# A change to a kernel

A Trainium2 kernel in raw Bass for eight cores. Each change is traced through the code before it is run; then its result is given, and at the end why.

## The inputs

From the reference program:

~~~python
D_MODEL = 1024
BATCH = 8
SEQ = 2048
DEPTH = 1
N_MEM = 256
CONV_DIM = 512
CONV_WIDTH = 31
N_HEADS = 8
N_KV_HEADS = 2
HEAD_DIM = 64
WINDOW = 128
BLOCK = 128
N_MEM_HEADS = 4
MEM_HEAD_DIM = 128
N_BUCKETS = 32
MAX_DISTANCE = 128
N_BRANCHES = 3
D_FF = int(math.ceil(8 * D_MODEL / 3 / 256)) * 256
DEEPNORM_ALPHA = (2 * DEPTH) ** 0.25
DEEPNORM_BETA = (8 * DEPTH) ** -0.25
LN_EPS = 1e-5
NEG_INF = -1e30
ATTN_Q_DIM = N_HEADS * HEAD_DIM
KV_DIM = N_KV_HEADS * HEAD_DIM
MEM_DIM = N_MEM_HEADS * MEM_HEAD_DIM
IN_WIDTHS = (2 * CONV_DIM, ATTN_Q_DIM, KV_DIM, KV_DIM, MEM_DIM, N_BRANCHES * D_MODEL)
IN_DIM = sum(IN_WIDTHS)
kernel_name = "hybrid_conv_window_gqa_memory_encoder"
def setup_inputs(seed: int = 0) -> dict:
    key = jax.random.key(seed)
    ks = jax.random.split(key, 24)
    f32 = jnp.float32
    L = DEPTH
    def nrm(k, shape, scale):
        return jax.random.normal(k, shape, f32) * scale
    beta = DEEPNORM_BETA
    return {
        "x": nrm(ks[0], (BATCH, SEQ, D_MODEL), 1.0),
        "mem": nrm(ks[1], (BATCH, N_MEM, D_MODEL), 1.0),
        "rel_bias": nrm(ks[2], (N_BUCKETS, N_HEADS), 0.5),
        "w_in": nrm(ks[3], (L, D_MODEL, IN_DIM), D_MODEL ** -0.5),
        "b_gate": nrm(ks[4], (L, N_BRANCHES * D_MODEL), 0.1),
        "conv_dw_w": nrm(ks[5], (L, CONV_WIDTH, CONV_DIM), CONV_WIDTH ** -0.5),
        "conv_dw_b": nrm(ks[6], (L, CONV_DIM), 0.02),
        "conv_ln_g": 1.0 + nrm(ks[7], (L, CONV_DIM), 0.02),
        "conv_ln_b": nrm(ks[8], (L, CONV_DIM), 0.02),
        "w_conv_out": nrm(ks[9], (L, CONV_DIM, D_MODEL), beta * CONV_DIM ** -0.5),
        "attn_sink": nrm(ks[10], (L, N_HEADS), 0.5),
        "w_attn_out": nrm(ks[11], (L, ATTN_Q_DIM, D_MODEL), beta * ATTN_Q_DIM ** -0.5),
        "w_mem_kv": nrm(ks[12], (L, D_MODEL, 2 * MEM_DIM), D_MODEL ** -0.5),
        "w_mem_out": nrm(ks[13], (L, MEM_DIM, D_MODEL), beta * MEM_DIM ** -0.5),
        "w_o": nrm(ks[14], (L, D_MODEL, D_MODEL), beta * D_MODEL ** -0.5),
        "ln1_g": 1.0 + nrm(ks[15], (L, D_MODEL), 0.02),
        "ln1_b": nrm(ks[16], (L, D_MODEL), 0.02),
        "w_ffn_in": nrm(ks[17], (L, D_MODEL, 2 * D_FF), D_MODEL ** -0.5),
        "w_ffn_out": nrm(ks[18], (L, D_FF, D_MODEL), beta * D_FF ** -0.5),
        "ln2_g": 1.0 + nrm(ks[19], (L, D_MODEL), 0.02),
        "ln2_b": nrm(ks[20], (L, D_MODEL), 0.02),
    }
~~~

## The kernel

This version passes the check below. Parts that the changes do not touch are left out, as marked.

~~~python
import math
import numpy as np
import concourse.bass as bass
import concourse.mybir as mybir
from concourse.bass_utils import run_bass_kernel_spmd
F32 = mybir.dt.float32
BF16 = mybir.dt.bfloat16
ALU = mybir.AluOpType
AF = mybir.ActivationFunctionType
D = 1024
T = 2048
NMEM = 256
IN_DIM = 5376
DFF = 2816
ALPHA = 2.0 ** 0.25
LN_EPS = 1e-5
KB = 1024
def _flat(deps):
    out = []
    for d in deps:
        if d is None:
            continue
        if isinstance(d, list):
            out.extend(_flat(d))
        elif isinstance(d, tuple) and len(d) > 0 and (d[0] == "E" or not isinstance(d[0], (tuple, list))):
            out.append(d)
        else:
            out.extend(_flat(d))
    return out
class Eng:
    def __init__(self, nc, eng, name, plan):
        self.nc, self.eng, self.name = nc, eng, name
        self.sem = nc.alloc_semaphore("sem_" + name)
        self.v = 0
        self.real = 0
        self.vmap = {}
        self.seen = {}
        self.plan = plan
        self.needed = set()
    def wait(self, deps):
        for tok in _flat(deps):
            if tok[0] == "E":
                _, src, v = tok
                k = id(src)
                if self.seen.get(k, 0) >= v:
                    continue
                self.seen[k] = v
                src.needed.add(v)
                if self.plan is not None:
                    self.eng.wait_ge(src.sem, src.vmap[v])
            else:
                sem, val = tok
                k = id(sem)
                if self.seen.get(k, 0) >= val:
                    continue
                self.eng.wait_ge(sem, val)
                self.seen[k] = val
    def run(self, fn, deps=(), inc=True):
        self.wait(deps)
        ins = fn()
        if inc:
            self.v += 1
            if self.plan is None or self.v in self.plan[self.name]:
                ins.then_inc(self.sem, 1)
                self.real += 1
                self.vmap[self.v] = self.real
            return ("E", self, self.v)
        return None
    def tok(self):
        return ("E", self, self.v)
class Slot:
    def __init__(self, nc, name):
        self.sem = nc.alloc_semaphore("dq_" + name)
        self.count = 0
    def tok(self):
        return (self.sem, self.count)
ORDER = (
    "wawawaawwawaaaawaawawwtamwawamtwwcmwaawuamcwtwcwawcmawcmmamcwawawcautwccamcuaacutwtwawmacmamwuwac"
    "cwcacwamccawwatwctwwacaagwaucwwacccaogmaggggcmoagacawgmccamtamgagcwoumcucwwcatwumcgacaawgcwmcaucc"
    "awkwacatmacaaakwwaawacctcwkwcacmctwacckaawaamwamcwkaummuaccmacktuawaamwacckcaaaawkaacatwbmauwmaam"
    "taauauaaaaaaaa"
)
def build_nc():
    plan = _build(None)[1]
    return _build(plan)[0]
def _build(plan):
    nc = bass.Bass("TRN2", target_bir_lowering=False)
    def din(name, shape):
        return nc.dram_tensor(name, list(shape), F32, kind="ExternalInput").ap()
    x_d = din("x", [T, D])
    xt_d = din("xt", [128, 4, 8, 512])
    memt_d = din("memt", [128, 8, NMEM])
    rbp_d = din("rbp", [32, 8])
    sinkp_d = din("sinkp", [1, 8])
    onehot_d = din("onehot", [32, 512])
    relvalid_d = din("relvalid", [1, 512])
    bgate_d = din("bgate", [128, 24])
    dwsc_d = din("dwsc", [128, 128])
    cvec_d = din("cvec", [128, 12])
    w_glu_d = din("w_glu", [128, 4, 2, 8, 128])
    w_q_d = din("w_q", [128, 8, 512])
    w_kv_d = din("w_kv", [128, 8, 256])
    w_qm_d = din("w_qm", [128, 8, 512])
    w_mkv_d = din("w_mkv", [128, 2, 8, 512])
    w_g_d = din("w_g", [128, 4, 3, 8, 256])
    w_out_d = din("w_out", [128, 4, 3, 4, 256])
    w_o_d = din("w_o", [128, 8, D])
    w_f1_d = din("w_f1", [22, 128, 4, 4, 128])
# ... lines 109 to 111 left out
    out_d = nc.dram_tensor("out", [T, D], F32, kind="ExternalOutput").ap()
    gexp_d = nc.dram_tensor("gexp_scratch", [8, 512], BF16, kind="Internal")
    u_d = nc.dram_tensor("u_scratch", [128, 4, T + 48], BF16, kind="Internal")
    w1b_d = nc.dram_tensor("w1_bf16_cache", [22, 128, 4, 4, 128], BF16, kind="Internal").ap()
    y_d = nc.dram_tensor("y_scratch", [T, D], F32, kind="Internal").ap()
    pe = Eng(nc, nc.tensor, "pe", plan)
    act = Eng(nc, nc.scalar, "act", plan)
    dve = Eng(nc, nc.vector, "dve", plan)
    pool = Eng(nc, nc.gpsimd, "pool", plan)
    sp = Eng(nc, nc.sync, "sp", plan)
    engines = [pe, act, dve, pool, sp]
    _slot_n = [0]
    def new_slot(name="s"):
        _slot_n[0] += 1
        return Slot(nc, f"{name}{_slot_n[0]}")
    def dma(e, out, in_, slot, deps=()):
        e.wait(deps)
        e.eng.dma_start(out=out, in_=in_).then_inc(slot.sem, 16)
        slot.count += 16
        return slot.tok()
    ARENA = nc.alloc_sbuf_tensor("arena", [128, int(203.75 * KB) // 2], BF16)
    def V(kb, shape, dt=BF16, p0=0):
# ... lines 134 to 146 left out
    ident_bf = nc.alloc_sbuf_tensor("ident_bf", [128, 128], BF16)
    ident_f = nc.alloc_sbuf_tensor("ident_f", [128, 128], F32)
    ones_bf = nc.alloc_sbuf_tensor("ones_bf", [128, 128], BF16)
    bgate = nc.alloc_sbuf_tensor("bgate_sb", [128, 24], F32)
    dwsc = nc.alloc_sbuf_tensor("dwsc_sb", [128, 128], F32)
    ident4 = nc.alloc_sbuf_tensor("ident4", [128, 32], F32)
    cvec = nc.alloc_sbuf_tensor("cvec_sb", [128, 12], F32)
    esink8 = nc.alloc_sbuf_tensor("esink8", [128, 8], F32)
    rb33 = nc.alloc_sbuf_tensor("rb33", [32, 8], F32)
    stt = nc.alloc_sbuf_tensor("stt", [128, 4, 4], F32)
    mvt = nc.alloc_sbuf_tensor("mvt", [128, 4, 4], F32)
    hsum = nc.alloc_sbuf_tensor("hsum", [128, 2, 16], F32)
    eps_t = nc.alloc_sbuf_tensor("eps_t", [128, 3], F32)
    rs16 = nc.alloc_sbuf_tensor("rs16", [128, 32], F32)
    dnt = nc.alloc_sbuf_tensor("dnt", [128, 2, 8], F32)
    rdt = nc.alloc_sbuf_tensor("rdt", [128, 2, 8], F32)
    cst_s = nc.alloc_sbuf_tensor("cst_s", [128, 4, 8], F32)
    ps = nc.alloc_psum_tensor("ps", [128, 8, 512], F32)
    psb = ps[:].bitcast(BF16)
    class Banks:
        def __init__(self):
            self.free = [[] for _ in range(8)]
            self.busy = [False] * 8
            self.split = True
            self.pairs = [0, 2]
            self.singles = [4, 5, 6, 7]
            self.ptr = 0
        def _take(self, b, n):
            deps = []
            for i in range(n):
                assert not self.busy[b + i]
                self.busy[b + i] = True
                deps += self.free[b + i]
                self.free[b + i] = []
            return b, deps
        def alloc(self, n=1):
            if self.split:
                return self._take((self.pairs if n == 2 else self.singles).pop(0), n)
            if n == 2 and self.ptr % 2:
                self.ptr = (self.ptr + 1) % 8
            b = self.ptr
            self.ptr = (self.ptr + n) % 8
            return self._take(b, n)
        def release(self, b, tok, n=1):
            for i in range(n):
                self.free[b + i].append(tok)
                self.busy[b + i] = False
            if self.split:
                (self.pairs if n == 2 else self.singles).append(b)
        def merge(self):
            assert not any(self.busy)
            self.split = False
    banks = Banks()
    def bank2(b):
        return ps[:, b:b + 2, :].rearrange("p a b -> p (a b)")
    def mm(out, lhsT, rhs, start, stop, deps=(), inc=False, onto=False):
        return pe.run(lambda: nc.tensor.matmul(out, lhsT, rhs, start=start, stop=stop, skip_group_check=onto), deps, inc)
    xT = V(0, [128, 4, 8, 512])
# ... lines 205 to 208 left out
    UW = T + 48
# ... lines 210 to 228 left out
    sp3 = nc.alloc_sbuf_tensor("sp3", [128, 4, 6], BF16)
    row6 = nc.alloc_sbuf_tensor("row6", [6, 512], BF16)
    msk = nc.alloc_sbuf_tensor("msk", [6, 2, 128], BF16)
# ... lines 232 to 246 left out
    t_small = dma(sp, esink8[:], sinkp_d.partition_broadcast(128).rearrange("p a b -> p (a b)"), s_small)
    def load(out, in_, deps=(), e=None, name="ld"):
        return dma(e or pool, out, in_, new_slot(name), deps)
    t_glu, t_xt = {}, [[None] * 2 for _ in range(4)]
    def load_glu(c, half=None):
        for i in ((1, 0) if half is None else (half,)):
            t_glu[c, i] = load(wglu[:, c, i], w_glu_d[:, c, i])
    def load_xt(k):
        for h in range(2):
            t_xt[k][h] = load(xT[:, k, 4 * h:4 * h + 4, :], xt_d[:, k, 4 * h:4 * h + 4, :])
# ... lines 257 to 269 left out
    t_eps = pool.run(lambda: nc.gpsimd.memset(eps_t[:, 1:2], 4.0 * LN_EPS))
# ... lines 271 to 292 left out
    def later(n, fn):
        due.append([n, fn])
    def tick():
        ready = []
        for d in due:
            d[0] -= 1
            if d[0] <= 0:
                ready.append(d)
        for d in ready:
            due.remove(d)
        for d in ready:
            d[1]()
    def evac(dst, src, deps):
        ev["i"] += 1
        if ev["i"] % 3:
            return act.run(lambda: nc.scalar.copy(dst, src), deps)
        return dve.run(lambda: nc.vector.tensor_copy(dst, src), deps)
    def group8(lhs, rhs, k, deps, out=None):
        b, dd = banks.alloc(1)
        for kc in range(8):
            tk = mm(ps[:, b, :], lhs(kc), rhs(kc), kc == 0, kc == 7,
                    [dd, deps, t_xt[k][0]] if kc == 0 else [t_xt[k][kc // 4]], inc=(kc == 7))
        return b, tk
# ... lines 316 to 319 left out
    def g_gate(k, c):
        b, tk = group8(lambda kc: wglu[:, c, 1, kc, :], lambda kc: xT[:, k, kc, :], k, [t_glu[c, 1]])
        r = gst["i"] % 3
        gst["i"] += 1
        assert th_free[r] is not None
        t = act.run(lambda: nc.scalar.activation(th2[r], ps[:, b, :], AF.Tanh, scale=0.5), [tk, th_free[r]])
        th_free[r] = None
        banks.release(b, t)
        gpend[k, c] = (r, t)
    def g_a(k, c):
        b, tk = group8(lambda kc: wglu[:, c, 0, kc, :], lambda kc: xT[:, k, kc, :], k, [t_glu[c, 0]])
        r, t = gpend.pop((k, c))
        t_u[k, c] = dve.run(lambda: nc.vector.scalar_tensor_tensor(
            out=U0[:, c, 32 + k * 512:32 + (k + 1) * 512], in0=th2[r], scalar=1.0, in1=ps[:, b, :],
            op0=ALU.add, op1=ALU.mult), [tk, t])
        banks.release(b, t_u[k, c])
        th_free[r] = [t_u[k, c]]
        u_store(k, c)
        uq_pump()
    def p_q(k, h):
        b, tk = group8(lambda kc: wq[:, kc, h * 128:(h + 1) * 128], lambda kc: xT[:, k, kc, :], k, [t_wq])
        t_q[k, h] = evac(qT[:, h, k * 512:(k + 1) * 512], ps[:, b, :], [tk])
        banks.release(b, t_q[k, h])
    def p_k(k):
        b, tk = group8(lambda kc: wkv[:, kc, 0:128], lambda kc: xT[:, k, kc, :], k, [t_wkv])
        t_k[k] = evac(kT[:, k * 512:(k + 1) * 512], ps[:, b, :], [tk])
        banks.release(b, t_k[k])
    def p_v(k):
        b, dd = banks.alloc(1)
        for i4 in range(4):
            for kc in range(8):
                tk = mm(ps[:, b, i4 * 128:(i4 + 1) * 128], xT[:, k, kc, i4 * 128:(i4 + 1) * 128],
                        wkv[:, kc, 128:256], kc == 0, kc == 7,
                        [dd, t_wkv, t_xt[k]] if (i4 == 0 and kc == 0) else (), inc=(i4 == 3 and kc == 7))
        t_v[k] = evac(vaug[:, 4 * k:4 * k + 4, :, 0:64], ps[:, b, :].rearrange("p (t g c) -> p t g c", t=4, g=2), [tk])
        banks.release(b, t_v[k])
    def p_qm(k, h):
        b, tk = group8(lambda kc: wqm[:, kc, h * 128:(h + 1) * 128], lambda kc: xT[:, k, kc, :], k, [t_wqm])
        t_qm[k, h] = evac(qmT[:, h, k * 512:(k + 1) * 512], ps[:, b, :], [tk])
        banks.release(b, t_qm[k, h])
    t_mk, t_mv = {}, {}
    wm_done = [None]
    def p_mk(h):
        b, dd = banks.alloc(1)
        for kc in range(8):
            tk = mm(ps[:, b, 0:256], wmk[:, 0, kc, h * 128:(h + 1) * 128], memT[:, kc, :],
                    kc == 0, kc == 7, [dd, t_wmk[0], t_memt] if kc == 0 else (), inc=(kc == 7))
        t_mk[h] = evac(kmT[:, h, :], ps[:, b, 0:256], [tk])
        banks.release(b, t_mk[h])
    def p_mv(mc):
        b, dd = banks.alloc(1)
        for kc in range(8):
            tk = mm(ps[:, b, :], memT[:, kc, mc * 128:(mc + 1) * 128], wmk[:, 1, kc, :],
                    kc == 0, kc == 7, [dd, t_wmk[1], t_memt] if kc == 0 else (), inc=(kc == 7))
        t_mv[mc] = evac(vm129[:, mc, :, 0:128], ps[:, b, :].rearrange("p (a b) -> p a b", a=4), [tk])
        banks.release(b, t_mv[mc])
        wm_done[0] = tk
    btab = {}
    I32 = mybir.dt.int32
    def rsqrt(v, y, tmp, dep):
        t = dve.run(lambda: nc.vector.tensor_scalar(
            out=y.bitcast(I32), in0=v.bitcast(I32), scalar1=-0.5, scalar2=1597463007.0,
            op0=ALU.mult, op1=ALU.add), [dep])
        for _ in range(3):
            t = dve.run(lambda: nc.vector.tensor_tensor(out=tmp, in0=y, in1=y, op=ALU.mult), [t])
            t = dve.run(lambda: nc.vector.scalar_tensor_tensor(
                out=tmp, in0=tmp, scalar=-0.5, in1=v, op0=ALU.mult, op1=ALU.mult), [t])
            t = dve.run(lambda: nc.vector.scalar_tensor_tensor(
                out=y, in0=tmp, scalar=1.5, in1=y, op0=ALU.add, op1=ALU.mult), [t])
        return t
    def setup_bias():
        b, dd = banks.alloc(1)
        t_g = mm(ps[0:8, b, :], rb33[:], oh, True, True, [t_rb, dd], inc=True)
        t_b0 = act.run(lambda: nc.scalar.activation(ge, ps[0:8, b, :], AF.Exp), [t_g])
        banks.release(b, t_b0)
        t_b1 = dve.run(lambda: nc.vector.tensor_tensor(out=geb, in0=ge, in1=rv, op=ALU.mult), [t_b0, t_small])
        btab["st"] = load(gexp_d.ap(), geb, [t_b1], sp)
        btab["rev"] = load(Brev, bass.AP(gexp_d, 0, [[1, 128], [512, 8], [1, 384]]), [btab["st"]])
    def setup_cw():
        id4b = bass.AP(ident4, 0, [[ident4[:].ap[0][0], 128], [0, 32], [1, 32]])
        for c in range(4):
            dwb = bass.AP(dwsc, dwsc[:, c * 32:c * 32 + 1].offset, [[dwsc[:].ap[0][0], 128], [1, 32], [0, 32]])
            btab["cw"] = dve.run(lambda: nc.vector.tensor_tensor(out=cw[:, c, :, :], in0=id4b, in1=dwb, op=ALU.mult),
                                 [t_small, t_id4])
    def setup_rev():
        for kb in range(3):
            src = bass.AP(Brev.tensor, Brev[:, 0, kb * 128 + 127:kb * 128 + 128].offset,
                          [[Brev.ap[0][0], 128], [384, 8], [-1, 128]])
            btab["t"] = dve.run(lambda: nc.vector.tensor_copy(expB[:, kb, :, :], src), [btab["rev"]])
# ... lines 409 to 415 left out
    def u_store(k, c):
        lo = 512 * k + (32 if k else 0)
        hi = 512 * k + (544 if k < 3 else UW - 512 * 3)
        ud_tok[k, c] = dma(sp, u_d.ap()[:, c, lo:hi], U0[:, c, lo:hi], ud_slot[4 * k + c], [t_u[k, c], t_pads])
    def uq_load(i):
        if i < 16:
            uq_pend.append(i)
            uq_pump()
    def uq_pump():
        while uq_pend:
            k, c = cunits[uq_pend[0]]
            if (min(k + 1, 3), c) not in t_u:
                return
            uq_issue(uq_pend.pop(0))
    def uq_issue(i):
        k, c = cunits[i]
        r3 = i % 3
        deps = [uq_free[r3], btab["st"], btab["cw"]] + [ud_tok[kk, c] for kk in range(max(k - 1, 0), min(k + 2, 4))]
        for r in range(4):
            lo = 32 + 512 * k - 15 + r
            src = bass.AP(u_d, c * UW + lo, [[4 * UW, 32], [32 * 4 * UW, 4], [1, 540]])
            uq_tok[i] = dma(sp, UQr[r3][32 * r:32 * r + 32, :, 0:540], src, uq_slot[r3], deps)
    cst = {"cv": [[], [], [], []], "h": [[], [], [], []], "q": [[], [], [], []], "tr": [], "row": [], "bfree": [], "sp": []}
    t_sT = {}
    def conv_steps(k):
        steps = []
        S = {}
# ... lines 443 to 458 left out
            def hcopy():
                S["h", c] = dve.run(lambda: nc.vector.tensor_copy(cvh[c], cvs[c]), [S["cv", c], cst["h"][c]])
# ... lines 461 to 494 left out
        def tr():
            b, dd = banks.alloc(1)
            for blk in range(4):
                t_t = pe.run(lambda: nc.tensor.transpose(psb[0:6, b, blk * 128:(blk + 1) * 128], sp3[:, blk, :], ident_bf[:]),
                             [S["sp"], dd, t_ident] if blk == 0 else (), inc=(blk == 3))
            cst["tr"] = [t_t]
            S["row"] = dve.run(lambda: nc.vector.tensor_copy(row6[:], psb[0:6, b, 0:512]), [t_t, cst["row"]])
            banks.release(b, S["row"])
        def bcast():
            b, dd = banks.alloc(2)
            for i in range(2):
                t_m = mm(ps[:, b + i, :], msk[:, i, :], row6[:], True, True, [S["row"], dd, t_msk], inc=(i == 1))
            cst["row"] = [t_m]
            S["bc"] = act.run(lambda: nc.scalar.copy(mrb.rearrange("p s t -> p (s t)"), bank2(b)), [t_m, cst["bfree"]])
            banks.release(b, S["bc"], 2)
        def z0(i):
            S["z0", i] = dve.run(lambda: nc.vector.tensor_tensor(out=cvs[i], in0=cvs[i], in1=meanb, op=ALU.subtract),
                                 [S["bc"], S["h", i]])
# ... lines 513 to 524 left out
                def fin_s():
                    t_sT[k, c] = dve.run(lambda: nc.vector.scalar_tensor_tensor(
                        out=U0[:, c, 512 * k:512 * k + 512], in0=th2[r], scalar=1.0, in1=cvs[c],
                        op0=ALU.add, op1=ALU.mult), [t_z2])
                    th_free[r] = [t_sT[k, c]]
                    cst["cv"][c] = [t_sT[k, c]]
# ... lines 531 to 550 left out
    def w_S(n, kb):
# ... lines 552 to 564 left out
        banks.release(b, t_p, 2)
        def mult():
            t_b = dve.run(lambda: nc.vector.tensor_tensor(
                out=flat, in0=flat, in1=expB[:, kb, :, :].rearrange("p a b -> p (a b)"), op=ALU.mult), [t_p])
            wst.setdefault(("S", n), []).append((kblk, rp, t_b))
# ... lines 570 to 612 left out
        def s0():
            w_S(n, 0)
        def s1():
            w_S(n, 1)
        def v():
            if 1 <= n <= 16:
                w_V(n - 1)
        def s2():
            w_S(n, 2)
# ... lines 622 to 630 left out
    def m_S(u):
        tt, h = munits[u]
        r = u % 2
        b, dd = banks.alloc(2)
        for mc in range(2):
            tk = mm(ps[:, b + mc, :], kmT[:, h, mc * 128:(mc + 1) * 128], qmT[:, h, tt * 512:(tt + 1) * 512],
                    True, True, [dd, t_mk[h], t_qm[tt, h]] if mc == 0 else (), inc=(mc == 1))
        mst["S", u] = act.run(lambda: nc.scalar.activation(
            PTm[r].rearrange("p a b -> p (a b)"), bank2(b), AF.Exp, scale=scale_m), [tk, PTm_free[r]])
        banks.release(b, mst["S", u], 2)
    def m_V(u):
# ... lines 642 to 644 left out
        assert om_free[r] is not None
        b, dd = banks.alloc(2)
        for tbl in range(4):
            for mc in range(2):
                tk = mm(ps[:, b + tbl // 2, (tbl % 2) * 256:(tbl % 2) * 256 + 129],
                        PTm[r][:, mc, tbl * 128:(tbl + 1) * 128], vm129[:, mc, h, :], mc == 0, mc == 1,
                        [t_e, dd, t_mv[0], t_mv[1], t_vm1] if (tbl == 0 and mc == 0) else (), inc=(tbl == 3 and mc == 1))
        PTm_free[r] = [tk]
        dn = mdn[:, r, :]
# ... lines 654 to 660 left out
        t_o = dve.run(lambda: nc.vector.tensor_tensor(
            out=omtm[r].rearrange("p (a b) c -> p a b c", a=2), in0=num, in1=rd_b, op=ALU.mult), [t_rc, om_free[r]])
        banks.release(b, t_o, 2)
        mst["V", u] = t_o
        om_free[r] = None
    def m_T(u):
        tt, h = munits[u]
        r = u % 2
        t_o = mst.pop(("V", u))
        b, dd = banks.alloc(1)
        for tbl in range(4):
            t_tr = pe.run(lambda: nc.tensor.transpose(
                psb[:, b, tbl * 128:(tbl + 1) * 128], omtm[r][:, tbl, :], ident_bf[:]),
                [t_o, dd, t_ident] if tbl == 0 else (), inc=(tbl == 3))
        om_free[r] = [t_tr]
        t_omT[u] = evac(qmT[:, h, tt * 512:(tt + 1) * 512], psb[:, b, 0:512], [t_tr])
        banks.release(b, t_omT[u])
    mdn = nc.alloc_sbuf_tensor("mdn", [128, 2, 4], F32)
    def m_steps(u):
        def s():
            if u < 16:
                m_S(u)
        def v():
            if 1 <= u <= 16:
                m_V(u - 1)
        return ([(1.0, s)] if u < 16 else []) + ([(1.0, v)] if u else [])
    merged = [V(54, [128, 2, T]), V(116.5, [128, 2, T]), V(124.5, [128, 2, T]), V(132.5, [128, 2, T])]
    wgs = [V(32, [128, 3, 8, 256]), V(175.75, [128, 3, 8, 256])]
    wos = [V(48, [128, 3, 4, 256]), V(187.75, [128, 3, 4, 256])]
    gb = [V(44 + 2 * i, [128, 512], F32) for i in range(2)] + [V(62 + 2 * i, [128, 512], F32) for i in range(3)]
    gb_free = [[] for _ in range(5)]
    t_wg, t_wo_ = {}, {}
    c_state = {"i": 0}
    t_mg = {}
    w1c = {"j": 0}
    w1_raw = {}
    def load_wg(dp, deps):
        r = dp % 2
        for b in range(3):
            t_wg[dp, b] = load(wgs[r][:, b], w_g_d[:, dp, b], deps)
    def load_wos(dp, deps):
        t_wo_[dp] = load(wos[dp % 2], w_out_d[:, dp], deps)
    def cache_w1(n):
        j0 = w1c["j"]
        w1c["j"] = min(22, j0 + n)
        t = load(w1b_d[j0:w1c["j"]], w_f1_d[j0:w1c["j"]], [pe.tok()])
        for j in range(j0, w1c["j"]):
            w1_raw[j] = t
    def fold(buf, dep):
        G = buf.rearrange("p s k c -> p s (k c)")
        t1 = dve.run(lambda: nc.vector.tensor_tensor(out=G[:, 4:6, :], in0=G[:, 1:3, :], in1=G[:, 0:2, :], op=ALU.subtract), [dep])
        t2 = dve.run(lambda: nc.vector.tensor_tensor(out=G[:, 6, :], in0=G[:, 2, :], in1=G[:, 4, :], op=ALU.subtract), [t1])
        return dve.run(lambda: nc.vector.tensor_tensor(out=G[:, 1, :], in0=G[:, 3, :], in1=G[:, 6, :], op=ALU.subtract), [t2])
    def c_gate(dp, tt, dci, b):
        dc = 2 * dp + dci
        wg = wgs[dp % 2]
        bk, tk = group8(lambda kc: wg[:, b, kc, dci * 128:(dci + 1) * 128], lambda kc: xT[:, tt, kc, :], tt, [t_wg[dp, b]])
        r = c_state["i"] % 5
        c_state["i"] += 1
        t = act.run(lambda: nc.scalar.activation(
            gb[r], ps[:, bk, :], AF.Tanh, bias=bgate[:, b * 8 + dc:b * 8 + dc + 1], scale=0.5), [tk, gb_free[r], t_bg])
        banks.release(bk, t)
        c_state[b] = (r, t)
    def c_out(dp, tt, dci, b):
        wo = wos[dp % 2]
        if b == 0:
            src = lambda kc: U0[:, kc, 512 * tt:512 * tt + 512]
# ... lines 728 to 731 left out
        else:
            src = lambda kc: qmT[:, kc, 512 * tt:512 * tt + 512]
            dep = [t_omT[u] for u in range(4 * tt, 4 * tt + 4)]
        bk, dd = banks.alloc(1)
        for kc in range(4):
            tk = mm(ps[:, bk, :], wo[:, b, kc, dci * 128:(dci + 1) * 128], src(kc), kc == 0, kc == 3,
                    [dd, t_wo_[dp], dep] if kc == 0 else (), inc=(kc == 3))
        r, t = c_state[b]
        t_y = dve.run(lambda: nc.vector.scalar_tensor_tensor(
            out=gb[r], in0=gb[r], scalar=1.0, in1=ps[:, bk, :], op0=ALU.add, op1=ALU.mult), [tk, t])
        banks.release(bk, t_y)
        c_state["y", b] = t_y
        c_state["last"] = tk
        if b == 1:
            r0 = c_state[0][0]
            c_state["s"] = pool.run(lambda: nc.gpsimd.tensor_tensor(out=gb[r0], in0=gb[r0], in1=gb[r], op=ALU.add),
                                    [c_state["y", 0], t_y])
            gb_free[r] = [c_state["s"]]
        elif b == 2:
            r0 = c_state[0][0]
            t_mg[dp, tt, dci] = pool.run(lambda: nc.gpsimd.tensor_tensor(
                out=merged[dp][:, dci, tt * 512:(tt + 1) * 512], in0=gb[r0], in1=gb[r], op=ALU.add), [c_state["s"], t_y])
            gb_free[r0] = [t_mg[dp, tt, dci]]
            gb_free[r] = [t_mg[dp, tt, dci]]
    def c_main(dp, tt):
        out = []
        for dci in range(2):
            for b in range(3):
                out.append((1.7, lambda dci=dci, b=b: c_gate(dp, tt, dci, b)))
                out.append((0.85, lambda dci=dci, b=b: c_out(dp, tt, dci, b)))
        return out
    def in_order(order, **queues):
        queues = {k: [it for it in q if it[1] is not None] for k, q in queues.items()}
        at = dict.fromkeys(queues, 0)
        for ch in order:
            queues[ch][at[ch]][1]()
            at[ch] += 1
            tick()
        assert all(at[k] == len(queues[k]) for k in queues)
    def straight(items):
        for _, f in items:
            f()
            tick()
    def g_list(k, cs=range(4)):
        return [it for c in cs for it in ((1.7, lambda c=c: g_gate(k, c)), (1.7, lambda c=c: g_a(k, c)))]
    def q_list(k):
        return [(1.7, lambda h=h: p_q(k, h)) for h in range(4)]
    def kv_list(k):
        return [(1.7, lambda: p_k(k)), (1.7, lambda: p_v(k))]
    def qm_list(k):
        return [(1.7, lambda h=h: p_qm(k, h)) for h in range(4)]
    def run(fn):
        return (0.0, fn)
    def cat(ls):
        return [x for l in ls for x in l]
    W = [w_steps(n) for n in range(17)]
    M = [m_steps(u) for u in range(17)]
    CV = [conv_steps(k) for k in range(4)]
    straight(g_list(0, [0]))
    setup_bias()
    t_wq = load(wq, w_q_d)
    t_wkv = load(wkv, w_kv_d)
    t_wqm = load(wqm, w_qm_d)
    t_memt = load(memT, memt_d)
    t_wmk = [load(wmk[:, i], w_mkv_d[:, i]) for i in range(2)]
    load_xt(2)
    load_xt(3)
    straight(g_list(0, [1]) + [run(setup_cw)] + g_list(1, [0, 1]) +
          g_list(0, [2]) + g_list(1, [2]) + g_list(0, [3]) + g_list(1, [3]))
    for i in range(3):
        uq_load(i)
    straight(q_list(0) + [run(setup_rev)] + kv_list(0) + q_list(1) + kv_list(1))
    mkv = [(0.9, lambda h=h: p_mk(h)) for h in range(4)] + [(1.7, lambda mc=mc: p_mv(mc)) for mc in range(2)]
    wg_slot = [new_slot("wga") for _ in range(3)]
    wos_slot = new_slot("wosa")
    def wg_drip(b, i):
        def go():
            assert (3, 3) in t_u
            t_wg[0, b] = dma(pool, wgs[0][:, b, 2 * i:2 * i + 2], w_g_d[:, 0, b, 2 * i:2 * i + 2], wg_slot[b], [pe.tok()])
        return (1.0, go, lambda: (3, 3) in t_u)
    def wos_drip(b):
        def go():
            assert (3, 3) in t_q
            t_wo_[0] = dma(pool, wos[0][:, b], w_out_d[:, 0, b], wos_slot, [pe.tok()])
        return (2.0, go, lambda: (3, 3) in t_q)
    def load_b():
        load_wg(1, [[t_sT[3, c] for c in range(4)]])
        load_wos(1, [])
        cache_w1(3)
    mains = (qm_list(0) + qm_list(1) + mkv + q_list(2) + kv_list(2) + g_list(2) + g_list(3) + q_list(3) + kv_list(3) +
             qm_list(2) + qm_list(3) + c_main(0, 0) + c_main(0, 1) + c_main(0, 2) + c_main(0, 3))
    in_order(ORDER, a=mains, w=cat(W), m=cat(M), t=[(0.3, lambda n=n: w_T(n)) for n in range(16)],
             u=[(0.3, lambda u=u: m_T(u)) for u in range(16)], c=cat(CV), g=[wg_drip(b, i) for b in range(3) for i in range(4)],
             o=[wos_drip(b) for b in range(3)], b=[(1.0, load_b)], k=[(1.0, lambda: cache_w1(1))] * 8)
    while due:
        tick()
    banks.merge()
    w_o_sb = V(140.5, [128, 8, D])
    ln1t = V(193.75, [128, 2, D], F32)
    ln2t = [V(0, [128, D], F32), V(12, [128, D], F32)]
    X1 = [V(o, [128, D], F32) for o in (156.5, 160.5, 164.5, 172.5)] + [V(68 + 4 * i, [128, D], F32) for i in range(12)]
    HB = [V(o, [128, D], F32) for o in (112, 58, 62)]
    x1T = V(0, [128, 2, 2, 8, 512])
    SA = V(156.5, [128, 3, 4, 512])
    x1b = [V(62 + 2 * i, [128, D]) for i in range(3)]
    w2 = [V(68 + 2 * j, [128, D]) for j in range(22)]
    actT = [V(116.5 + 2 * j, [128, 1024]) for j in range(20)] + [V(54, [128, 1024]), V(56, [128, 1024])]
    w1s = [V(o, [128, 7, 4, 128]) for o in (32, 39, 46, 186.5)]
    TU = [V(168.5 + 2 * i, [128, 512], F32) for i in range(3)]
    TG = [V(174.5 + 2 * i, [128, 512], F32) for i in range(6)]
    junk = V(201.75, [128, D])
    a_done = pe.tok()
    for i in range(2):
        gb[i] = V(168.5 + 2 * i, [128, 512], F32)
        gb_free[i] = [gb_free[i], a_done]
    cache_w1(4)
    t_ln1 = load(ln1t, bass.AP(ln1_d.tensor, 0, [[0, 128], [D, 2], [1, D]]), [a_done, t_sT[3, 3]], sp)
    load_wg(2, [pe.tok()])
    load_wos(2, [])
    cache_w1(4)
    straight(cat([c_main(1, tt) for tt in range(4)]))
    load_wg(3, [pe.tok()])
    load_wos(3, [])
    t_wo = load(w_o_sb, w_o_d, [a_done])
    cache_w1(3)
    straight(cat([c_main(2, tt) for tt in range(4)]))
    dp2_done = pe.tok()
    w1_tok = {}
    s_w2 = new_slot("w2")
    e_state = {}
    a_tok = {}
    w2_tok = {}
    def load_w2(j):
        w2_tok[j] = load(w2[j], w_f2_d[:, j, :], x1_free[4 + j // 2])
    w1_free = [[dp2_done], [dp2_done, gb_free[0]], [dp2_done, gb_free[1]], []]
    w1_slot = [new_slot("w1") for _ in range(4)]
    def load_w1(u):
        if u < 44 and u not in w1_tok:
            w1_tok[u] = dma(sp, w1s[u % 4][:, 0:4], w1b_d[u % 22], w1_slot[u % 4], [w1_free[u % 4], w1_raw[u % 22]])
    def fold_w1(u):
        if u < 44 and u not in w1_folded:
            w1_folded.add(u)
            w1_tok[u] = fold(w1s[u % 4], w1_tok[u])
    w1_folded = set()
    t_x, x1_st, x1_free = {}, {}, {}
    x_slot = [new_slot("x") for _ in range(16)]
    st_slot = [new_slot("st") for _ in range(16)]
    def load_x(tb, deps):
        t_x[tb] = dma(sp, X1[tb], x_d[tb * 128:(tb + 1) * 128, :], x_slot[tb], deps)
    for u in range(3):
        load_w1(u)
    for tb in range(3):
        load_x(tb, [dp2_done])
    straight(c_main(3, 0))
    for u in range(3):
        straight(c_main(3, u + 1))
        fold_w1(u)
    c_done = pe.tok()
    g_done = t_mg[3, 3, 1]
    w1_free[3] = [c_done, g_done]
    for tb in (3, *range(4, 16)):
        load_x(tb, [c_done, g_done])
    load_w1(3)
    t_silu = act.run(lambda: nc.scalar.activation(dnt[:, 0, 0:1], eps_t[:, 0:1], AF.Silu), [c_done, t_eps])
    x1b_free = [[g_done], [g_done], [g_done]]
    def ln_stats(buf, deps, k):
        st = stt[:, k % 4, :]
        return act.run(lambda: nc.scalar.activation(junk, buf, AF.Square, accum_out=st[:, 1:2]), deps)
    def ln_tiny(t_st, k, sum_ap, ei):
        st = stt[:, k % 4, :]
        mv = mvt[:, k % 4, :]
        t1 = dve.run(lambda: nc.vector.tensor_scalar(
            out=mv[:, 0:1], in0=sum_ap, scalar1=1.0 / D, scalar2=None, op0=ALU.mult), [t_st])
        t2 = dve.run(lambda: nc.vector.scalar_tensor_tensor(
            out=mv[:, 1:2], in0=mv[:, 0:1], scalar=mv[:, 0:1], in1=eps_t[:, ei:ei + 1],
            op0=ALU.mult, op1=ALU.subtract), [t1, t_eps])
        return dve.run(lambda: nc.vector.scalar_tensor_tensor(
            out=mv[:, 1:2], in0=st[:, 1:2], scalar=1.0 / D, in1=mv[:, 1:2], op0=ALU.mult, op1=ALU.subtract), [t2])
    def ln_rstd(t3, k, out):
        return pool.run(lambda: nc.gpsimd.tensor_tensor(
            out=out, in0=mvt[:, k % 4, 1:2], in1=eps_t[:, 2:3], op=ALU.pow), [t3, t_eps])
    def ln_center(buf, tab, k, deps):
        return dve.run(lambda: nc.vector.scalar_tensor_tensor(
            out=buf, in0=buf, scalar=mvt[:, k % 4, 0:1], in1=tab, op0=ALU.subtract, op1=ALU.mult), deps)
    def ln_scale(buf, dst, rs, tab, deps):
        return dve.run(lambda: nc.vector.scalar_tensor_tensor(
            out=dst, in0=buf, scalar=rs, in1=tab, op0=ALU.mult, op1=ALU.add), deps)
    def ln_scale_ap(buf, rs, tab, deps):
        t = act.run(lambda: nc.scalar.activation(buf, buf, AF.Identity, scale=rs), deps)
        return pool.run(lambda: nc.gpsimd.tensor_tensor(out=buf, in0=buf, in1=tab, op=ALU.add), [t])
    d_state = {}
    t_x1T = [None] * 16
    def d_mm(tb, mid=lambda: None):
        bO, dO = banks.alloc(2)
        for half in range(2):
            for kc in range(8):
                tk = mm(ps[:, bO + half, :], merged[kc // 2][:, kc % 2, tb * 128:(tb + 1) * 128],
                        w_o_sb[:, kc, half * 512:(half + 1) * 512], kc == 0, kc == 7,
                        [dO, t_wo] + [t_mg[dp, tb // 4, i] for dp in range(4) for i in range(2)]
                        if (half == 0 and kc == 0) else (), inc=(half == 1 and kc == 7))
            if half == 0:
                mid()
        d_state["mm", tb] = (bO, tk)
    def d_H(tb):
        bO, tk = d_state.pop(("mm", tb))
        xb = X1[tb]
        t_h = dve.run(lambda: nc.vector.scalar_tensor_tensor(
            out=xb, in0=xb, scalar=2.0 * ALPHA, in1=bank2(bO), op0=ALU.mult, op1=ALU.add,
            accum_out=hsum[:, 0, tb:tb + 1]), [tk, t_x[tb]])
        banks.release(bO, t_h, 2)
        d_state["h", tb] = t_h
    def d_S(tb):
        d_state["st", tb] = ln_stats(X1[tb], [d_state.pop(("h", tb)), c_done, d_state.get(("st", tb - 1))], tb)
    def d_small(tb):
        mv = mvt[:, tb % 4, :]
        sm = hsum[:, 0, tb:tb + 1]
        d_state["mean", tb] = act.run(lambda: nc.scalar.activation(mv[:, 0:1], sm, AF.Identity, scale=1.0 / D))
        t1 = act.run(lambda: nc.scalar.activation(mv[:, 1:2], sm, AF.Square, scale=1.0 / D))
        t2 = act.run(lambda: nc.scalar.activation(
            mv[:, 3:4], stt[:, tb % 4, 1:2], AF.Identity, bias=eps_t[:, 1:2], scale=1.0 / D), [d_state["st", tb]])
        t3 = pool.run(lambda: nc.gpsimd.tensor_tensor(out=mv[:, 1:2], in0=mv[:, 3:4], in1=mv[:, 1:2], op=ALU.subtract), [t1, t2])
        d_state["rs", tb] = ln_rstd(t3, tb, rs16[:, tb:tb + 1])
    y_pend = []
    def d_Y(tb):
        d_state["y", tb] = ln_center(X1[tb], ln1t[:, 0, :], tb, [d_state["mean", tb], d_state["st", tb], t_ln1])
        def store():
            x1_st[tb] = dma(sp, y_d[tb * 128:(tb + 1) * 128, :], X1[tb], st_slot[tb], [d_state["y", tb]])
        y_pend.append(store)
    def d_C(tb):
        r = tb % 3
        t_ln = ln_scale(X1[tb], x1b[r], rs16[:, tb:tb + 1], ln1t[:, 1, :], [d_state["rs", tb], d_state["y", tb], x1b_free[r]])
        d_state["cb", tb] = t_ln
        x1_free[tb] = [x1_st[tb], t_ln]
    def d_Tpe(tb):
        r = tb % 3
        t_cb = d_state.pop(("cb", tb))
        bT, dT = banks.alloc(1)
        for kc in range(8):
            t_tr = pe.run(lambda: nc.tensor.transpose(
                psb[:, bT, kc * 128:(kc + 1) * 128], x1b[r][:, kc * 128:(kc + 1) * 128], ident_bf[:]),
                [t_cb, dT] if kc == 0 else (), inc=(kc == 7))
        x1b_free[r] = [t_tr]
        d_state["tr", tb] = (bT, t_tr)
    def d_Tev(tb):
        bT, t_tr = d_state.pop(("tr", tb))
        t_x1T[tb] = act.run(lambda: nc.scalar.copy(
            x1T[:, tb // 8, (tb // 4) % 2, :, (tb % 4) * 128:(tb % 4 + 1) * 128], psb[:, bT, :].rearrange("p (a b) -> p a b", a=8)), [t_tr])
        banks.release(bT, t_x1T[tb])
    s_out = [new_slot("out") for _ in range(3)]
# ... lines 981 to 983 left out
    def e_start():
        e_state["dep"] = pe.tok()
        hb_free[1] = [e_state["dep"]]
    sa_tok = {}
    def e_sums(P, deps):
        A11, A12 = x1T[:, P, 0, 0:4, :], x1T[:, P, 0, 4:8, :]
        A21, A22 = x1T[:, P, 1, 0:4, :], x1T[:, P, 1, 4:8, :]
        def sub(out, a, b, d=(), op=ALU.subtract):
            f = "p k t -> p (k t)"
            return dve.run(lambda: nc.vector.tensor_tensor(
                out=out.rearrange(f), in0=a.rearrange(f), in1=b.rearrange(f), op=op), d)
        t1 = sub(SA[:, 0], A21, A22, [t_x1T[8 * P:8 * P + 8], deps], ALU.add)
        t2 = sub(SA[:, 1], SA[:, 0], A11, [t1])
        t3 = sub(A21, A11, A21)
        t4 = sub(SA[:, 2], A12, SA[:, 1], [t2])
        sa_tok[P] = [None, t1, t2, t3, t4]
# ... lines 1000 to 1002 left out
    def f1_operands(u):
        P, v = u // 22, u % 22
        return (P, v // 2, v % 2, w1s[u % 4], x1T[:, P, 0, 0:4, :], x1T[:, P, 0, 4:8, :],
                x1T[:, P, 1, 0:4, :], x1T[:, P, 1, 4:8, :])
    def prod(b, W, form, rhs, first, deps):
        for kc in range(4):
            tk = mm(ps[:, b, :], W[:, form, kc, :], rhs[:, kc, :], first and kc == 0, kc == 3,
                    deps if kc == 0 else (), inc=(kc == 3), onto=not first)
        return tk
    def grab(buf, b, deps):
        return act.run(lambda: nc.scalar.copy(buf, ps[:, b, :]), deps)
    def plus(buf, b, deps):
        return dve.run(lambda: nc.vector.tensor_tensor(out=buf, in0=buf, in1=ps[:, b, :], op=ALU.add), deps)
    def silu(buf, src, deps):
        return act.run(lambda: nc.scalar.activation(buf, src, AF.Silu), deps)
    def times(dst, up, gate, deps, eng=None):
        if eng is None:
            return pool.run(lambda: nc.gpsimd.tensor_tensor(out=dst, in0=up, in1=gate, op=ALU.mult), deps)
        return dve.run(lambda: nc.vector.tensor_tensor(out=dst, in0=up, in1=gate, op=ALU.mult), deps)
    def f1_period(cur, prev, fill=lambda: None, part=None, extra=lambda: None):
# ... lines 1023 to 1062 left out
        if cur is not None and "tu" not in unit[cur]:
            s = unit[cur]
            t = prod(s["x"], W, 6, SA[:, 1], False, [s["t1"], sa_tok[P][2]])
            s["tu"] = grab(s["T"][1], s["x"], [t, free.get("12"), tg0])
            if not up:
                s["g11"] = silu(s["T"][0], s["T"][0], [s["c11"]])
        if prev is not None:
            t = prod(q["x"], Wq, 1, A22q, False, [q["t3"]])
            if not upq:
                q["g22"] = silu(q["T"][2], q["T"][2], [q["c22"]])
                q["g21"] = silu(q["T"][3], ps[:, q["x"], :], [t, d_free[0]])
                banks.release(q["x"], q["g21"])
            else:
                a_tok[2 * iq, 1] = d_free[0] = times(j1[:, 512:1024], ps[:, q["x"], :], g["T"][3], [t, g["g21"], e_state["dep"]], dve)
                banks.release(q["x"], d_free[0])
            fill()
            t = prod(z, Wq, 2, SA[:, 2], False, [q["c22"], sa[4]])
            w1_free[prev % 4] = [t]
            e_state["mm"] = t
            q["c12"] = plus(q["T"][1], z, [t, q["tu"]])
            banks.release(z, q["c12"])
            if not upq:
                def later12():
                    q["g12"] = silu(q["T"][1], q["T"][1], [q["c12"]])
                silu12.append(later12)
            else:
                a_tok[2 * iq + 1, 1] = times(j2[:, 512:1024], q["T"][2], g["T"][2], [q["c22"], g["g22"], e_state["dep"]])
                c_free[0] = c_free[1] = a_tok[2 * iq + 1, 1]
                a_tok[2 * iq + 1, 0] = times(j2[:, 0:512], q["T"][1], g["T"][1], [q["c12"], g["g12"]])
                t_free["u",]["12"] = t_free["g", iq % 2]["12"] = a_tok[2 * iq + 1, 0]
        if cur is not None and part is None:
            fold_w1(cur + 2)
    c_free = [None, None]
    d_free = [None]
    def load_hb(tb):
        if tb < 16:
            r = tb % 3
            hb_tok[tb] = dma(sp, HB[r], y_d[tb * 128:(tb + 1) * 128, :], hb_slot[r], [x1_st[tb], hb_free[r]])
    f2_jobs = {}
    def f2_mms(tb):
        c0 = (tb % 8) * 128
        hh = (tb % 8) // 4
        bO, dO = banks.alloc(2)
        if tb % 8:
            order = [(half, j) for half in range(2) for j in range(22)]
        else:
            order = [(half, j) for js in (range(20), range(20, 22)) for half in range(2) for j in js]
        def job(half, j):
            return mm(ps[:, bO + half, :], actT[j][:, c0:c0 + 128], w2[j][:, half * 512:(half + 1) * 512], j == 0, j == 21,
                      [dO if j == 0 else None, w2_tok[j], a_tok[j, hh]], inc=((half, j) == (1, 21)))
        return bO, [lambda half=half, j=j: job(half, j) for half, j in order]
    def f2_mm(tb, hooks):
        bO, jobs = f2_jobs.pop(tb, None) or f2_mms(tb)
        for i, f in enumerate(jobs):
            if len(jobs) - i in hooks:
                hooks[len(jobs) - i]()
            tk = f()
        return bO, tk
    def f2_block(tb, hooks={}):
        r = tb % 3
        bO, tk = f2_mm(tb, hooks)
        xb = HB[r]
        t_h = dve.run(lambda: nc.vector.scalar_tensor_tensor(
            out=xb, in0=xb, scalar=ALPHA, in1=bank2(bO), op0=ALU.mult, op1=ALU.add,
            accum_out=hsum[:, 1, tb:tb + 1]), [tk, hb_x[tb]])
        banks.release(bO, t_h, 2)
        t_st2 = ln_stats(xb, [t_h], tb)
        t3 = ln_tiny(t_st2, tb, hsum[:, 1, tb:tb + 1], 0)
        t_rs2 = ln_rstd(t3, tb, rs16[:, 16 + tb:17 + tb])
        def rows():
            t_y = ln_center(xb, ln2t[0], tb, [t3, e_state["ln2"]])
            t_ln = ln_scale(xb, xb, rs16[:, 16 + tb:17 + tb], ln2t[1], [t_rs2, t_y])
            hb_free[r] = [dma(sp, out_d[tb * 128:(tb + 1) * 128, :], xb, s_out[r], [t_ln])]
            load_hb(tb + 3)
        if tb == 7:
            return rows
        rows()
    hb_x = {}
    def hb_prep(tb):
        if tb < 16:
            hb_x[tb] = ln_scale_ap(HB[tb % 3], rs16[:, tb:tb + 1], ln1t[:, 1, :], [hb_tok[tb], d_state["rs", tb]])
    def d_lines(t, lo, hi):
        while y_pend:
            y_pend.pop(0)()
        if lo <= t - 4 < hi:
            d_Tpe(t - 4)
        if lo <= t < hi:
            d_S(t)
            d_small(t)
        if lo <= t - 4 < hi:
            d_Tev(t - 4)
    def d_rows(t, lo, hi):
        while y_pend:
            y_pend.pop(0)()
        if lo <= t - 2 < hi:
            d_C(t - 2)
        if lo <= t - 1 < hi:
            d_Y(t - 1)
    def d_chain(t, lo, hi):
        d_lines(t, lo, hi)
        d_rows(t, lo, hi)
    def f1_begin(u, second=False):
        f1_period(u, None, part="second" if second else "head")
    for tb in range(16):
# ... lines 1167 to 1190 left out
    def f1_drain(u, tb):
        f2_jobs[tb] = f2_mms(tb)
        def fill():
            for _ in range(5):
                f2_jobs[tb][1].pop(0)()
        f1_period(None, u, fill)
    f1_drain(21, 0)
    assert not w2_order
    load_w1(24)
    load_w1(25)
    f1_done = [e_state["mm"]]
    for i in range(2):
        e_state["ln2"] = load(ln2t[i], bass.AP(ln2_d.tensor, D * i, [[0, 128], [1, D]]), f1_done, sp)
    hb_free[0] = [x1_free[15]]
    hb_free[2] = x1b_free
    for P in range(2):
        if P == 0:
            e_sums(1, [e_state["mm"]])
            for tb in range(3):
                load_hb(tb)
            hb_prep(0)
        for tb in range(8 * P, 8 * P + 8):
            if tb not in (7, 15):
                hb_prep(tb + 1)
            rows7 = f2_block(tb, {24: lambda: f1_begin(22), 8: lambda: f1_begin(22, True)} if tb == 7 else {})
            if tb in (1, 2):
                fold_w1(23 + tb)
        if P == 0:
            for u in range(22, 44):
                f1_period(u, u - 1 if u > 22 else None, extra=rows7 if u == 23 else lambda: None)
                if u == 32:
                    hb_prep(8)
            f1_drain(43, 8)
    sp.wait([s.tok() for s in s_out])
    return nc, {e.name: set(e.needed) for e in engines}
def _t5_bucket_np(rel):
    half, max_exact = 16, 8
    base = np.where(rel > 0, half, 0)
    n = np.abs(rel)
    nf = np.maximum(n, 1).astype(np.float32)
    large = max_exact + (np.log(nf / np.float32(max_exact)) / np.float32(math.log(128 / max_exact))
                         * np.float32(half - max_exact)).astype(np.int32)
    large = np.minimum(large, half - 1)
    return base + np.where(n < max_exact, n, large)
def _consts():
    j = np.arange(512)
    rel = j - 255
    valid = (np.abs(rel) <= 128) & (j < 511)
    bucket = _t5_bucket_np(rel.astype(np.int32))
    onehot = np.zeros((32, 512), np.float32)
    onehot[bucket[valid], j[valid]] = 1.0
    relvalid = valid.astype(np.float32)[None, :]
    return onehot, relvalid
# ... lines 1244 to 1281 left out
def kernel(**inputs):
    in_maps = prepare_inputs(inputs)
    nc = build_nc()
    res = run_bass_kernel_spmd(nc, in_maps, core_ids=list(range(8)))
    return np.stack([np.asarray(r["out"], np.float32) for r in res.results], 0)
~~~

## The check

Each version is built for the chip and then run in the instruction-level simulator with its race detector on. The run must end, and the outputs must be finite and agree with the reference within bounds. A version can fail by a data race, a semaphore race, a deadlock, NaN or inf, wrong values, a read of memory that it has not written, or a refusal by the build. The simulator fills memory that was never written with NaN and refuses most reads of bytes that still belong to an earlier tile. The race detector takes semaphore waits and drains, with what follows from them, as order. Queue order serves between TensorE's matmuls and transposes, except in the row-tile case below; on another engine it does not order a compute instruction's write after an earlier compute instruction's read, whatever the distance. It also counts as data races, when nothing orders them, two engines on one PSUM bank and 32-partition quadrant, reads included; two matmuls from different row tiles of one tiling mode into one bank and quadrant; and two Pool instructions in which different Q7 cores both read or both write the same 16 partitions, the cores being counted from each operand's start partition. A wait on an engine's compute instruction covers its earlier compute instructions. Most reads of SBUF or PSUM bytes last written under another tensor's name are refused, padding included.

## Change 1, to the kernel above

~~~diff
--- before.py
+++ after.py
@@ -76,8 +76,8 @@
         return (self.sem, self.count)
 ORDER = (
     "wawawaawwawaaaawaawawwtamwawamtwwcmwaawuamcwtwcwawcmawcmmamcwawawcautwccamcuaacutwtwawmacmamwuwac"
-    "cwcacwamccawwatwctwwacaagwaucwwacccaogmaggggcmoagacawgmccamtamgagcwoumcucwwcatwumcgacaawgcwmcaucc"
-    "awkwacatmacaaakwwaawacctcwkwcacmctwacckaawaamwamcwkaummuaccmacktuawaamwacckcaaaawkaacatwbmauwmaam"
+    "cwcacwamccawwatwctwwacaagwaucwwacccaogmaggggcmoagacawgmccamtamgagcwoumcucwwatwumcgaaacwgccwmcaucc"
+    "awkwacatmacaaakwwaawacctcwkwcacmtwakacawacamcwamcwkaummuaccmacktuawaamwacckcaaaawkaacatwbmauwmaam"
     "taauauaaaaaaaa"
 )
 def build_nc():
@@ -698,8 +698,8 @@
         r = dp % 2
         for b in range(3):
             t_wg[dp, b] = load(wgs[r][:, b], w_g_d[:, dp, b], deps)
-    def load_wos(dp, deps):
-        t_wo_[dp] = load(wos[dp % 2], w_out_d[:, dp], deps)
+            if b == 0:
+                t_wo_[dp] = load(wos[r], w_out_d[:, dp])
     def cache_w1(n):
         j0 = w1c["j"]
         w1c["j"] = min(22, j0 + n)
@@ -816,7 +816,6 @@
         return (2.0, go, lambda: (3, 3) in t_q)
     def load_b():
         load_wg(1, [[t_sT[3, c] for c in range(4)]])
-        load_wos(1, [])
         cache_w1(3)
     mains = (qm_list(0) + qm_list(1) + mkv + q_list(2) + kv_list(2) + g_list(2) + g_list(3) + q_list(3) + kv_list(3) +
              qm_list(2) + qm_list(3) + c_main(0, 0) + c_main(0, 1) + c_main(0, 2) + c_main(0, 3))
@@ -847,11 +846,9 @@
     cache_w1(4)
     t_ln1 = load(ln1t, bass.AP(ln1_d.tensor, 0, [[0, 128], [D, 2], [1, D]]), [a_done, t_sT[3, 3]], sp)
     load_wg(2, [pe.tok()])
-    load_wos(2, [])
     cache_w1(4)
     straight(cat([c_main(1, tt) for tt in range(4)]))
     load_wg(3, [pe.tok()])
-    load_wos(3, [])
     t_wo = load(w_o_sb, w_o_d, [a_done])
     cache_w1(3)
     straight(cat([c_main(2, tt) for tt in range(4)]))
@@ -1118,6 +1115,42 @@
                 hooks[len(jobs) - i]()
             tk = f()
         return bO, tk
+    def f2_last(tb):
+        c0 = (tb % 8) * 128
+        r = tb % 3
+        xb = HB[r]
+        b, dO = banks.alloc(2)
+        b3, d3 = banks.alloc(1)
+        out = [bank2(b)[:, 0:512], bank2(b)[:, 512:768], ps[:, b3, 0:256]]
+        st, mv = stt[:, tb % 4, :], mvt[:, tb % 4, :]
+        tok = []
+        for i, (lo, n) in enumerate(((0, 512), (512, 256), (768, 256))):
+            for j in range(22):
+                tk = mm(out[i], actT[j][:, c0:c0 + 128], w2[j][:, lo:lo + n], j == 0, j == 21,
+                        [dO, d3, a_tok[j, 1]] if i == 0 else (), inc=(j == 21))
+            tok.append(tk)
+        sm = [hsum[:, 1, tb:tb + 1], mv[:, 3:4]]
+        sq = [st[:, 1:2], st[:, 2:3]]
+        parts = [(0, 768), (768, 1024)]
+        t_sq = []
+        for i, (lo, hi) in enumerate(parts):
+            t_h = dve.run(lambda: nc.vector.scalar_tensor_tensor(
+                out=xb[:, lo:hi], in0=xb[:, lo:hi], scalar=ALPHA, in1=bank2(b)[:, 0:768] if i == 0 else out[2], op0=ALU.mult, op1=ALU.add,
+                accum_out=sm[i]), [tok[1 + i], hb_x[tb]])
+            t_sq.append(act.run(lambda: nc.scalar.activation(junk[:, lo:hi], xb[:, lo:hi], AF.Square, accum_out=sq[i]), [t_h]))
+        t1 = dve.run(lambda: nc.vector.tensor_scalar(
+            out=mv[:, 0:1], in0=sm[0], scalar1=sm[1], scalar2=1.0 / D, op0=ALU.add, op1=ALU.mult), [t_h])
+        t2 = dve.run(lambda: nc.vector.scalar_tensor_tensor(
+            out=mv[:, 1:2], in0=mv[:, 0:1], scalar=mv[:, 0:1], in1=eps_t[:, 0:1],
+            op0=ALU.mult, op1=ALU.subtract), [t1, t_eps])
+        t3 = dve.run(lambda: nc.vector.tensor_scalar(
+            out=st[:, 3:4], in0=sq[0], scalar1=sq[1], scalar2=1.0 / D, op0=ALU.add, op1=ALU.mult), t_sq)
+        t3 = dve.run(lambda: nc.vector.tensor_tensor(out=mv[:, 1:2], in0=st[:, 3:4], in1=mv[:, 1:2], op=ALU.subtract), [t2, t3])
+        t_rs = ln_rstd(t3, tb, rs16[:, 16 + tb:17 + tb])
+        t_y = [ln_center(xb[:, lo:lo + 512], ln2t[0][:, lo:lo + 512], tb, [t_sq, t1]) for lo in (0, 512)]
+        for i, lo in enumerate((0, 512)):
+            t_ln = ln_scale(xb[:, lo:lo + 512], xb[:, lo:lo + 512], rs16[:, 16 + tb:17 + tb], ln2t[1][:, lo:lo + 512], [t_rs, t_y[i]])
+            dma(sp, out_d[tb * 128:(tb + 1) * 128, lo:lo + 512], xb[:, lo:lo + 512], s_out[r], [t_ln])
     def f2_block(tb, hooks={}):
         r = tb % 3
         bO, tk = f2_mm(tb, hooks)
@@ -1212,6 +1245,9 @@
         for tb in range(8 * P, 8 * P + 8):
             if tb not in (7, 15):
                 hb_prep(tb + 1)
+            if tb == 15:
+                f2_last(tb)
+                break
             rows7 = f2_block(tb, {24: lambda: f1_begin(22), 8: lambda: f1_begin(22, True)} if tb == 7 else {})
             if tb in (1, 2):
                 fold_w1(23 + tb)
~~~

### Trace

Step 1. The diff, in order.
- `ORDER`, second and third strings: letters move; this touches the emission order of queues, banks 0-7 in split mode, and `later` ticks.
- `load_wg`/`load_wos`: `load_wos` goes; `load_wg` loads `wos[r]` right after branch 0, with no deps.
- `load_b` and the dp 2 and 3 sites lose their `load_wos` calls.
- `f2_last(tb)` is new: three PSUM regions, `stt`, `mvt`, `hsum`, `junk`, `HB[r]`, two stores on `s_out[r]`.
- The final loop calls `f2_last(15)` and breaks.

Step 2. Does `ORDER` still match the queues? `in_order` indexes each queue and ends with `assert all(at[k] == len(queues[k]) ...)`. Second string, changed tail: old `cwwcatwumcgacaawgcwmcaucc`, new `cwwatwumcgaaacwgccwmcaucc`. Both have 25 letters: c 9, w 5, a 5, g 2, m 2, u 2 is not quite the split, because t also occurs. Correction by removing the c letters: both leave `wwatwumgaaawgwmau`, and both have 8 c. Third string: old `cmctwacckaawaamwamcw`, new `cmtwakacawacamcwamcw`. Without c, both give `mtwakaawaamwamw`, and both have 5 c. The counts hold, and only c steps move, always later.

Step 3. Which c steps are delayed? Counting c gives 13 in the first string, 25 in the second (to 38), and 18 in the third (to 56), so 14 per `conv_steps(k)`. The moved ones are 32 to 34 (k=2, steps 4 to 6) and 46 to 48 (k=3, steps 4 to 6). Does a consumer now come before its producer? `mains` has 50 projection items, then 12 per `c_main(0, tt)`; tt=2 begins at a 75 and tt=3 at a 87. Step 14 of k=2 is c 42 and of k=3 is c 56; neither place moves. `load_b` needs `t_sT[3, c]`, and the letters from c 56 to b are unchanged. The consumers keep their distance.

Step 4. Can the shorter spacing break a step? In k=2, steps 6 and 7 become adjacent (`gcc`), where five letters separated the start of one from the other. Within the printed parts, `tr` sets `S["row"]` at once and `bcast` sets `S["bc"]` at once. The bodies of conv_c, stats, split, fin and the list of conv steps are left out, so a `later` needed across that gap cannot be settled here. The printed w, m and main steps release banks within the same call, so the moved c steps meet no bank held by those. Tokens come only from instructions already emitted, so a moved step cannot make a wait cycle. Nothing printed fails.

Step 5. Does the wos load without deps overwrite live weights? `load_wg(2, [pe.tok()])`: r=0, branch 0 runs `dma(pool, ...)`, whose `e.wait(deps)` puts the wait on the Pool queue; then `load(wos[r], w_out_d[:, dp])` is issued behind it. Unless that token is already covered by `seen`, the wait is emitted there; if covered, Pool waited earlier. The token covers all of `c_main(0, *)`, the readers of `wos[0]`. For dp=3, the token covers `c_main(1, *)`, the readers of `wos[1]`. For dp=1 the wait is on all `t_sT[3, c]`, the same one that stood before the old call. `c_out` waits `t_wo_[dp]`, set at each site. dp=0 still uses `wos_drip`. This closes on the in-order Pool waits.

Step 6. Banks in `f2_last(15)`. `alloc(2)` gives an even b and `alloc(1)` gives b+2 mod 8; the earlier blocks have released theirs, and dO and d3 are waited at the first matmul. Regions: bank b, 512 columns; bank b+1, 256; bank b3, 256. Each fits a bank and has its own start at j=0, so no `first_mm` clears another's partial sum (the Trainium skill's PSUM page makes that region one bank by quadrants). DVE reads b and b+1 after `tok[1]`, when PE is writing b3: no shared bank. b3 is read after `tok[2]`. No collision.

Step 7. Operands of the matmuls. c0 = 7*128 = 896, which lies in columns 512 to 1023, so `a_tok[j, 1]` is the right half, and it is waited for each j. `w2_tok` is dropped, but PE waited every one in earlier blocks and order on that queue follows those waits. For i=1 and 2 the same tiles are read again.

Step 8. HB and hb_x. r=0; `hb_prep(15)` runs at tb=14; `load_hb(15)` ran in rows of tb=12 after `hb_free[0]`. Both STT instructions wait `hb_x[tb]`. The columns 0-767 and 768-1023 are disjoint, so Square on the first part does not meet the second STT. `junk` is split likewise; the previous Square (tb 14) was waited by DVE in `ln_tiny(14)`, before `t_h`, which ACT waits.

Step 9. Small tiles, k=15%4=3. `sm[1]` is `mv[:, 3:4]`, last written by ACT and read by Pool in `d_small(15)`; that Pool read precedes `ln_rstd`, whose token gates `hb_prep(15)`, whose Pool add is `hb_x[15]`. So the DVE write is ordered. `mv[:, 0:1]`: DVE's own `ln_center(11)` read it; queue order is not enough for a write after a read, but `t1` waits `[t_h]`, a later DVE token, which covers it. `mv[:, 1:2]`: the Pool pow of tb 11 is covered by `hb_x[15]`. `st[:, 1:2]`: DVE read it for tb 11, and ACT's wait on `t_h` covers that. `st[:, 2:3]` and `st[:, 3:4]` are written before they are read: `t3` waits t_sq, and the subtraction waits `[t2, t3]`.

Step 10. Values. mean = (s0+s1)/1024; mv1 = mean² - eps; st3 = (q0+q1)/1024; the difference is variance + eps, as `ln_tiny` forms it. The pow gives rs16 column 31. fp32 [P,1] pointer scalars beside an immediate are legal on VectorE by the Trainium skill's VectorE page. Two-SBUF-input operations start at partition 0 on both sides, so the quadrant hang has no A instruction.

Step 11. Rows. `ln_center` waits `[t_sq, t1]`, so ACT's reads of xb are over and the mean exists. `ln_scale` waits `[t_rs, t_y[i]]`. `e_state["ln2"]` is not waited, but DVE waited it from tb=0 on. No new exposure arises for `ln2t`.

Step 12. Stores. Two DMAs on `s_out[0]` add 16 each; nothing waits the intermediate value, and `sp.wait([s.tok() for s in s_out])` waits the total, which only both can reach. The break is on the last iteration of P=1, after `f1_drain(43, 8)` was consumed, and no tb follows.

Step 13. Weighing. No printed line yields a fault. The riskiest new access is the reuse of `mv[:, 3:4]` as an accumulator, closed by `[tok[1 + i], hb_x[tb]]`. The remaining doubt is the closer spacing of the unseen conv steps in `ORDER`. The forecast is a pass.

Verdict before the run: it passes the check (chance of passing: 86 in 100).

### Result

The version passed the check. It also gave the right result on a Trainium2 chip.

## Why change 1 passed

A near version failed with a data race:

~~~text
PsumBankConflict: PSUM bank conflict (core 0): DVE READ(ps) and the earlier PE WRITE(ps) both use PSUM bank 7, partitions 0-31, and nothing orders them: the earlier instruction is PE instruction #5626 and engine DVE is only synchronized with PE instructions through #5605.
Prior Instruction I-10682 :  PE Matmult out=[dt.float32@ps_set+3840:[[4096, 128], [1, 256]]] in=[dt.bfloat16@arena_set+56064:[[104320, 128], [1, 256]], dt.bfloat16@arena_set+28544:[[104320, 128], [1, 128]]] start_tensor_calc=False stop_tensor_calc=False tile_size=(128, 128) tile_position=(0, 0) 
[cut]
~~~

From that version to this one:

~~~diff
--- before.py
+++ after.py
@@ -1121,10 +1121,12 @@
         xb = HB[r]
         b, dO = banks.alloc(2)
+        b3, d3 = banks.alloc(1)
+        out = [bank2(b)[:, 0:512], bank2(b)[:, 512:768], ps[:, b3, 0:256]]
         st, mv = stt[:, tb % 4, :], mvt[:, tb % 4, :]
         tok = []
         for i, (lo, n) in enumerate(((0, 512), (512, 256), (768, 256))):
             for j in range(22):
-                tk = mm(bank2(b)[:, lo:lo + n], actT[j][:, c0:c0 + 128], w2[j][:, lo:lo + n], j == 0, j == 21,
-                        [dO, a_tok[j, 1]] if i == 0 else (), inc=(j == 21))
+                tk = mm(out[i], actT[j][:, c0:c0 + 128], w2[j][:, lo:lo + n], j == 0, j == 21,
+                        [dO, d3, a_tok[j, 1]] if i == 0 else (), inc=(j == 21))
             tok.append(tk)
         sm = [hsum[:, 1, tb:tb + 1], mv[:, 3:4]]
@@ -1134,5 +1136,5 @@
         for i, (lo, hi) in enumerate(parts):
             t_h = dve.run(lambda: nc.vector.scalar_tensor_tensor(
-                out=xb[:, lo:hi], in0=xb[:, lo:hi], scalar=ALPHA, in1=bank2(b)[:, lo:hi], op0=ALU.mult, op1=ALU.add,
+                out=xb[:, lo:hi], in0=xb[:, lo:hi], scalar=ALPHA, in1=bank2(b)[:, 0:768] if i == 0 else out[2], op0=ALU.mult, op1=ALU.add,
                 accum_out=sm[i]), [tok[1 + i], hb_x[tb]])
             t_sq.append(act.run(lambda: nc.scalar.activation(junk[:, lo:hi], xb[:, lo:hi], AF.Square, accum_out=sq[i]), [t_h]))
~~~

The easiest place to break was the overlap of VectorE's first evacuation with the third matmul group. The first `scalar_tensor_tensor` waits, of TensorE's tokens, only `tok[1]`, the end of group 2, and reads `bank2(b)[:, 0:768]`, so banks b and b+1, while TensorE goes on to group 3. `b3, d3 = banks.alloc(1)` with `out[2]` as `ps[:, b3, 0:256]` sends that group to a third bank, and `in1=... else out[2]` reads it after `tok[2]`.

In the near version group 3 wrote `bank2(b)[:, 768:1024]`. The message's output offset 3840 is 7*512+256, the upper half of bank 7, so b was 6. The moving operand at element 56064 is 109.5 KiB, that is `w2[20]` plus 768 columns, so the pair's PE matmul is group 3, j=20. VectorE was synchronised only through #5605, which fits the last matmul of group 2; #5626 is the 21st after it. The columns were disjoint, but the bank was shared. The rule is in the message and the PSUM page: engines collide by bank and quadrant, not by address. With b at 6, b3 is bank 0, and `d3`, waited at group 1, carries that bank's earlier release.

The trace in hindsight. Step 6 decided it: "DVE reads b and b+1 after `tok[1]`, when PE is writing b3: no shared bank" is the protection the near version lacked. Step 13 named `mv[:, 3:4]` as riskiest instead; that access is closed as step 9 says. Step 2's "c 9" is false; the count is 8, as corrected there. Steps 3 and 4 rest partly on left-out lines: equal step counts per `conv_steps`, the bodies of the conv steps, and bank release in the w steps. The passing run settles the `ORDER` doubt for the simulator, and the chip gave the right result in its own run. Step 11's wait names only the second `ln2` load's token, since the loop overwrites `e_state["ln2"]`; that predates the change, and the passing run reports no race there.

To carry over. When a matmul output is split so that another engine can read an early part while TensorE writes the rest, check that the early read and the late write share no PSUM bank and quadrant; disjoint columns are not enough.
